# A change to a kernel

A Trainium2 kernel in Tile. Each change is traced through the code before it is run; then its result is given, and at the end why.

## The inputs

From the reference program:

~~~python
D_MODEL = 1024
BATCH = 1
SEQ = 256
DEPTH = 4
DEC_BATCH = 8
DEC_SEQ = 8
PAST_LEN = 2048
PAGE_SIZE = 128
F32 = jnp.float32
N_MIXERS = 4
N_META = 16
CHUNK = 128
EXPAND = 2
D_INNER = EXPAND * D_MODEL
NORM_EPS = 1e-6
L_LRU = (DEPTH + 3) // 4
L_S5 = (DEPTH + 2) // 4
L_RWKV = (DEPTH + 1) // 4
L_RET = DEPTH // 4
LRU_CONV_W = 4
LRU_BLOCKS = 16
LRU_BLOCK = D_INNER // LRU_BLOCKS
LRU_C = 8.0
S5_GROUP = 16
S5_GROUPS = D_INNER // S5_GROUP
S5_STATE = 64
RWKV_HEAD = 64
RWKV_HEADS = D_INNER // RWKV_HEAD
RWKV_DECAY_LORA = 64
RWKV_A_LORA = 64
RWKV_LN_EPS = 64e-5
RET_HEADS = 4
RET_DK = D_MODEL // RET_HEADS
RET_DV = D_INNER // RET_HEADS
ROPE_BASE = 10000.0
kernel_name = 'hybrid_lru_s5_rwkv7_retention_step'
~~~

## The kernel

This version passes the check below. Parts that the changes do not touch are left out, as marked.

~~~python
import itertools, math
from contextlib import ExitStack
import numpy as np
import concourse.bass as bass
import concourse.tile as tile
from concourse import mybir
from concourse._compat import with_exitstack
F32 = mybir.dt.float32
F32R = mybir.dt.float32r
AF = mybir.ActivationFunctionType
ALU = mybir.AluOpType
PSUM = bass.MemoryType.PSUM
DRAM = bass.MemoryType.DRAM
P = 128
# ... lines 15 to 18 left out
NS = 8
TS = 8
NSAM = NS * TS
NMETA = 16
NP = 272
N = NSAM + NP
EPS = 1e-6
LN_EPS = 64e-5
CB = 11
XP = NS * CB
XW = XP + 3 + NP
CW = XW - 3
NPAIR = 64
SN = 64
SC = 16
# ... lines 34 to 40 stand in the diff
NB = 384
HB = 32
LR_ = 64
NH = 4
DK = 256
DV = 512
# ... lines 47 to 67 left out
def layout(i):
    a = {}
    vec = Vecs()
    x = np.concatenate([i["x_sample"].reshape(NSAM, D), i["meta_tokens"], i["x_prompt"].reshape(-1, D)], axis=0)
# ... lines 72 to 83 left out
    vec.add("lam", part_cols(i["lru_lam"][0]))
# ... lines 85 to 92 left out
    def gn(t):
        return t.reshape(NPAIR, 2, SN).transpose(1, 2, 0).reshape(P, NPAIR)
    ldt = np.broadcast_to(i["s5_log_dt"][0][:, None], (2 * NPAIR, SN))
    a["l1_a"] = np.ascontiguousarray(np.stack([gn(ldt), gn(i["s5_a_re"][0]), gn(i["s5_a_im"][0])], axis=1))
    a["l1_b"] = np.ascontiguousarray(np.stack(
        [i[n][0].reshape(NPAIR, 2, SN, SC).transpose(1, 2, 0, 3).reshape(P, NPAIR, SC) for n in ("s5_b_re", "s5_b_im")], axis=2))
    a["l1_c"] = np.ascontiguousarray(np.stack(
        [i[n][0].reshape(NPAIR, 2, SC, SN).transpose(1, 3, 0, 2).reshape(P, NPAIR, SC) for n in ("s5_c_re", "s5_c_im")], axis=2))
    a["l1_d"] = np.ascontiguousarray(i["s5_d"][0].reshape(NPAIR, 2 * SC).T)
    a["l1_s"] = np.ascontiguousarray(np.stack(
        [i[n][0].reshape(NS, NPAIR, 2, SN).transpose(2, 3, 1, 0).reshape(P, NPAIR, NS) for n in ("state_s5_re", "state_s5_im")], axis=1))
# ... lines 104 to 122 left out
    same = np.tile((ti[:, None] // TS == ti[None] // TS).astype(np.float32), (1, 2))
    gm = np.stack([lower * same, lower, lower], axis=1)
    a["l2_gm"] = np.ascontiguousarray(np.concatenate([gm, gm], axis=0))
    bm = np.tile((ti[:, None] // TS == np.arange(NS)[None]).astype(np.float32), (2, 1))
    a["l2_bm"] = np.ascontiguousarray(np.concatenate([bm, np.tile(np.eye(2, dtype=np.float32), (P // 2, 1))], axis=1))
    keep = np.ones((P, N), np.float32)
    keep[:, 0:NSAM:TS] = 0.0
    keep[:, NSAM::CH] = 0.0
# ... lines 131 to 141 left out
def retention_consts():
    half = DK // 2
    inv = np.float32(10000.0) ** (-np.arange(half, dtype=np.float32) / np.float32(half))
    tok = np.concatenate([np.tile(np.arange(TS), NS), np.arange(NP)])
    seq = np.concatenate([np.repeat(np.arange(NS), TS), np.full(NP, NS)])
    pos = np.concatenate([PAST + tok[:NSAM], tok[NSAM:]]).astype(np.float32)
    ang = (pos[:, None] * inv[None]).astype(np.float32).T.astype(np.float64)
    cs = np.stack([np.cos(ang), np.sin(ang)], axis=1).astype(np.float32)
    mask = np.zeros((P, NH, NM), np.float32)
    dec = np.zeros((P, NH, 3), np.float32)
    qd = np.zeros((P, NH, NSAM), np.float32)
    for h, lg in enumerate(LOG_G):
        for (c0, n), o in zip(TILES, MOFF):
            keys, qs = np.arange(c0, c0 + n), np.arange(0 if c0 == 0 else c0, N)
            d = tok[None, qs] - tok[keys, None]
            ok = (seq[None, qs] == seq[keys, None]) & (d >= 0)
            mask[:n, h, o : o + len(qs)] = np.where(ok, np.exp(np.maximum(d, 0) * lg) / math.sqrt(DK), 0.0)
            last = np.where(seq[keys] < NS, TS - 1, NP - 1)
            dec[:n, h, MOFF.index(o)] = np.exp((last - tok[keys]) * lg) / math.sqrt(DK)
        qd[:, h] = np.exp((tok[:NSAM] + 1.0) * lg)[None]
    return np.ascontiguousarray(cs), mask, dec, qd
OUTS = [
# ... lines 164 to 166 left out
    ("s5", (P, 2, NPAIR, NS + 1)),
# ... lines 168 to 173 left out
def collect(r):
    y = r["y"].transpose(2, 1, 0).reshape(N, D)
    out = [y[NSAM + NMETA :].reshape(1, -1, D), y[:NSAM].reshape(NS, TS, D)]
    pr, sa = [], []
    def both(p, s):
        pr.append(p[None])
        sa.append(s[None])
    conv = r["lru_conv"].transpose(2, 3, 1, 0).reshape(NS + 1, 3, E)
    both(conv[NS:], conv[:NS])
    h = r["lru_h"].transpose(2, 1, 0).reshape(NS + 1, E)
    both(h[NS:], h[:NS])
    s5 = r["s5"].reshape(2, SN, 2, NPAIR, NS + 1).transpose(2, 4, 3, 0, 1).reshape(2, NS + 1, 2 * NPAIR, SN)
    both(s5[0, NS:], s5[0, :NS])
    both(s5[1, NS:], s5[1, :NS])
    sh = r["shift"].transpose(2, 1, 0).reshape(NS + 1, D)
    both(sh[NS:], sh[:NS])
    both(r["wkv_p"].reshape(2, HD, KE, HD).transpose(2, 0, 3, 1).reshape(1, 2 * KE, HD, HD),
         r["wkv_s"].reshape(2, HD, KE, NS, HD).transpose(3, 2, 0, 4, 1).reshape(NS, 2 * KE, HD, HD))
    both(r["ret_p"].transpose(0, 2, 1, 3).reshape(1, NH, DK, DV),
         r["ret_s"].transpose(1, 0, 3, 2, 4).reshape(NS, NH, DK, DV))
    return out + pr + sa
MUL, ADD, SUB = ALU.mult, ALU.add, ALU.subtract
# ... lines 196 to 225 left out
    def tile(self, shape, dtype, tag, name, bufs=None):
        return self.pool.tile(shape, dtype, tag=tag, name=name, bufs=self.n[tag])
def banks(k, **n):
# ... lines 229 to 231 left out
    k.ps = k.ps2 = Banks(k.psx.enter_context(k.tc.tile_pool(name="ps", bufs=1, space=PSUM)), n)
def make_ctx(ctx, tc, A, at):
    k = K()
    k.nc, k.tc, k.A = tc.nc, tc, A
# ... lines 236 to 248 left out
    nc.sync.dma_start(k.x[:, KD // 2 :], A["x"][:, KD // 2 :])
    nc.sync.dma_start(k.vec, A["vec"])
    nc.gpsimd.dma_start(k.ident, A["ident"])
    nc.gpsimd.memset(k.ones, 1.0)
    k.dram = ctx.enter_context(tc.tile_pool(name="dram", bufs=1, space=DRAM))
# ... lines 254 to 261 stand in the diff
            t = c.tile([P, 1], F32, name=f"b{len(k.cst)}")
            nc.gpsimd.memset(t, v)
            k.cst[v] = t
        return k.cst[v]
    k.bias = bias
# ... lines 267 to 273 left out
TABLES = {0: (AF.Exp, AF.Tanh), 3: (AF.Sqrt,), 5: (AF.Ln,), 6: (AF.Ln, AF.Exp), 9: (AF.Sin,), 18: (AF.Silu, AF.Tanh), 11: (AF.Gelu_apprx_tanh, AF.Tanh)}
def place_tables(nc):
    every = {f for s in TABLES.values() for f in s}
    for block in nc.main_func.blocks:
        ins = [i for i in block.instructions if i.engine == mybir.EngineType.Activation]
        uses = [(n, i.func) for n, i in enumerate(ins) if isinstance(i, mybir.InstActivation) and i.func in every]
        loads, have = {}, ()
        sets = {n: i.act_func_set_id for n, i in enumerate(ins) if isinstance(i, mybir.InstLoadActFuncSet)}
        at = 0
        for u, (n, f) in enumerate(uses):
# ... lines 284 to 286 left out
            if f in have:
                continue
            runs = {s: next((r for r, (_, g) in enumerate(uses[u:]) if g not in fs), len(uses)) for s, fs in TABLES.items()}
# ... lines 290 to 318 left out
def split_weight(k, st, eng=None, pool=None, bufs=2, tags=("whi", "wlo"), parts=None):
    hi, lo = parts or ((pool or k.wp).tile([P, 8, P], F32R, tag=t, name=t, bufs=bufs) for t in tags)
    hf, lf = (t.rearrange("p a b -> p (a b)")[:, : st.shape[1]] for t in (hi, lo))
    k.nc.scalar.copy(hf, st)
    n = st.shape[1]
    at = (0, 5 * n // 8, n) if eng == "both" else (0, n)
    for e, a, b in zip((k.nc.vector, k.nc.gpsimd) if eng == "both" else (eng or k.nc.vector,), at, at[1:]):
        e.tensor_tensor(lf[:, a:b], st[:, a:b], hf[:, a:b].bitcast(F32), op=ALU.subtract)
    return hi, lo
def weights_ahead(k, seq, first=1, place={}):
    raw = [load_weight(k, *seq[n][1:]) for n in range(2)]
    parts = []
    for n in range(len(seq)):
        if n + 2 < len(seq):
            raw.append(load_weight(k, *seq[n + 2][1:]))
        while len(parts) < min(n + 1 + (n >= first), len(seq)):
# ... lines 335 to 343 left out
        for _ in dense_steps(k, out, weight(k, w, m, b, n, eng=eng), xh, xl, b, n):
# ... lines 345 to 359 left out
def split(k, hi, lo, src, eng=None):
    k.nc.scalar.copy(hi, src)
    (eng or k.nc.vector).tensor_tensor(lo, src, hi.bitcast(F32), op=ALU.subtract)
def rstd_of(k, ms, scale, eps, name, load=True):
# ... lines 364 to 367 left out
    nc.scalar.activation(r, ms, AF.Ln, bias=k.bias(eps), scale=scale)
    nc.scalar.activation(r, r, AF.Exp, bias=0.0, scale=-0.5)
# ... lines 370 to 396 left out
    for j, _ in enumerate(pre_norm(k, l, pin)):
# ... lines 398 to 404 left out
        for _ in range(2 if j > 2 else 0):
# ... lines 406 to 408 left out
    for _ in behind:
# ... lines 410 to 472 left out
    nc.scalar.activation(ln, ms, AF.Ln, bias=k.bias(EPS), scale=1.0 / D)
    nc.scalar.activation(r, ln, AF.Exp, bias=0.0, scale=-0.5)
# ... lines 475 to 477 left out
        nc.scalar.activation(rr, ln, AF.Exp, bias=0.0, scale=-1.0)
# ... lines 479 to 483 left out
        for t, (src, f, kw) in zip((ln, ln, k.r), ((ms, AF.Relu, {}), (ln, AF.Ln, dict(bias=k.bias(EPS), scale=1.0 / D)), (ln, AF.Exp, dict(bias=0.0, scale=-0.5)))):
# ... lines 485 to 492 left out
    for eng, xs, zs, r_ in shares:
# ... lines 494 to 506 left out
def layer0(k, O, prep):
    nc, tc, A = k.nc, k.tc, k.A
# ... lines 509 to 511 left out
    for _ in pre_norm(k, 0):
        pass
    ws = k.ws
    with ExitStack() as ctx:
# ... lines 516 to 521 left out
        lam = V(k, "lam")
# ... lines 523 to 551 left out
        ab, bb, yh, yl = [], [], [], []
# ... lines 553 to 564 left out
        def conv(e_, u, pu):
            us = u[:, :XP].rearrange("p (b c) -> p b c", c=CB)
            nc.scalar.copy(us[:, :, 3:], seqs(pu[:, :NSAM]))
            nc.scalar.copy(u[:, XP + 3 :], pu[:, NSAM:])
            nc.gpsimd.tensor_copy(oc[:, e_, :NS], us[:, :, TS:])
            nc.gpsimd.tensor_copy(oc[:, e_, NS], u[:, XW - 3 :])
            xc = w2.tile([P, CW], F32, tag="xc", name="xc", bufs=LAG + 1)
            nc.scalar.activation(xc, u[:, :CW], AF.Identity, bias=V(k, "cb", e_), scale=V(k, "cw0", e_))
# ... lines 573 to 575 left out
        def gates(e_):
# ... lines 577 to 584 left out
            nc.scalar.activation(tr, pr, AF.Tanh, bias=hba[:, e_ : e_ + 1], scale=0.5)
            nc.scalar.activation(ti, pi, AF.Tanh, bias=hbx[:, e_ : e_ + 1], scale=0.5)
            ab.append(etile(f"a{e_}"))
            bb.append(etile(f"b{e_}"))
            nc.scalar.activation(ab[e_][:, 1:], tr, AF.Exp, bias=c4[:, e_ : e_ + 1], scale=c4[:, e_ : e_ + 1])
            nc.scalar.activation(tb[:, e_], tr, AF.Tanh, bias=c2[:, e_ : e_ + 1], scale=c2[:, e_ : e_ + 1])
            nc.vector.scalar_tensor_tensor(bb[e_][:, 1:], ti, 1.0, xc, op0=ALU.add, op1=ALU.mult)
            nc.vector.scalar_tensor_tensor(bb[e_][:, 1:], ab[e_][:, 1:], 1.0, bb[e_][:, 1:], op0=ALU.add, op1=ALU.mult)
            nc.gpsimd.memset(ab[e_][:, 0 : XP + 1 : CB], 0.0)
            yield
        for e_ in range(KE):
# ... lines 596 to 598 left out
            pu = k.ps.tile([P, 512], F32, tag="mm", name="pu")[:, :N]
            before = gates(e_ - LAG) if e_ >= LAG else iter(())
            for j, _ in enumerate(whole_steps(k, pu, next(ws), blocks(k.xn))):
# ... lines 602 to 605 left out
            conv(e_, us[e_], pu)
        pgs = [None] * KE
        def gate(e_, before=iter(())):
            pgs[e_] = k.ps.tile([P, 512], F32, tag="mm", name="pg")[:, :N]
            for j, _ in enumerate(whole_steps(k, pgs[e_], next(ws), blocks(k.xn))):
# ... lines 611 to 620 left out
        for j in range(4):
            tf = tb[:, 4 * j : 4 * j + 4].rearrange("p a b -> p (a b)")
            nc.scalar.activation(tf, tf, AF.Sqrt, bias=0.0, scale=0.25)
# ... lines 624 to 627 left out
        for e_ in range(KE):
            a_, b_ = ab[e_], bb[e_]
# ... lines 630 to 632 left out
            nc.gpsimd.tensor_copy(oh[:, e_, :NS], b_[:, TS : XP : CB])
# ... lines 634 to 637 left out
            hs = b_[:, 1 : 1 + XP].rearrange("p (b c) -> p b c", c=CB)[:, :, :TS]
            nc.vector.tensor_tensor(seqs(tg[:, :NSAM]), hs, seqs(tg[:, :NSAM]), op=ALU.mult)
            nc.vector.tensor_tensor(tg[:, NSAM:], b_[:, 1 + XP :], tg[:, NSAM:], op=ALU.mult)
# ... lines 641 to 643 left out
            if e_ + 4 < KE:
                gate(e_ + 4)
                continue
# ... lines 647 to 654 left out
        for _ in prep:
# ... lines 656 to 663 left out
def layer1_weights(k, pools):
    nc, tc, A = k.nc, k.tc, k.A
# ... lines 666 to 668 left out
    scratch = pe.tile([P, 2 * QP * P // NPAIR, NPAIR], F32, tag="vs", name="scratch")
    taken = [0]
    def small(name, n=1):
        taken[0] += n
        return scratch[:, taken[0] - 1] if n == 1 else scratch[:, taken[0] - n : taken[0]]
    def tt(o, a, b, op, eng=nc.vector):
        eng.tensor_tensor(o, a, b, op=op)
# ... lines 676 to 682 stand in the diff
    tt(mag, dt, are, MUL)
    nc.scalar.activation(mag, mag, AF.Exp, scale=0.25)
    tt(mag, mag, mag, MUL)
    tt(mag, mag, mag, MUL)
    tt(ang, dt, aim, MUL)
    lam = [None] + [small(f"lam{n}", 2) for n in range(1, 5)]
    magic = 1.5 * 2.0**23
    yield
    for n, (shift, off) in enumerate(((0.25, math.pi / 2), (0.0, 0.0))):
        kq, r = small(f"kq{n}"), small(f"rr{n}")
        nc.vector.tensor_scalar(kq, ang, 1.0 / (2 * math.pi), shift, op0=MUL, op1=ADD)
        nc.vector.tensor_scalar(kq, kq, magic, None, op0=ADD)
# ... lines 695 to 702 stand in the diff
        tt(t[2], xr, li, MUL, eng)
        tt(t[3], xi, lr, MUL, eng)
        for o in o_re:
            tt(o[0], o[1](t[0]), o[1](t[1]), SUB, eng)
        for o in o_im:
            tt(o[0], o[1](t[2]), o[1](t[3]), ADD, eng)
    one = lambda o: [(o, lambda x: x)]
    st = [small(f"st{n}") for n in range(4)]
# ... lines 711 to 718 stand in the diff
    l1m, den = small("l1m"), small("den")
    nc.vector.tensor_scalar(l1m, lam[1][:, 0], 1.0, None, op0=SUB)
    tt(den, are, are, MUL)
    tt(st[0], aim, aim, MUL)
    tt(den, den, st[0], ADD)
    nc.vector.reciprocal(den, den)
    tt(st[0], l1m, are, MUL)
    tt(st[1], lam[1][:, 1], aim, MUL)
    tt(st[0], st[0], st[1], ADD)
    tt(f[:, 0], st[0], den, MUL)
    tt(st[2], lam[1][:, 1], are, MUL)
    tt(st[3], l1m, aim, MUL)
    tt(st[2], st[2], st[3], SUB)
    tt(f[:, 1], st[2], den, MUL)
    yield
    G = pp.tile([P, 2, NPAIR, TC], F32, name="G")
    H = pp.tile([P, 2, NPAIR, TC], F32, name="H")
    nc.vector.tensor_copy(G[:, :, :, TC - 1], f)
    for s_ in range(TC - 1):
        cmul(one(G[:, 0, :, s_]), one(G[:, 1, :, s_]), lam[TC - 1 - s_][:, 0], lam[TC - 1 - s_][:, 1], f[:, 0], f[:, 1], st, nc.vector)
    for d_ in range(TC):
        nc.gpsimd.tensor_copy(H[:, :, :, d_], lam[d_ + 1])
    yield
    dcol = pp.tile([2 * SC, NPAIR], F32, name="dcol")
# ... lines 743 to 747 left out
    nc.gpsimd.dma_start(dK.rearrange("p (q a) b -> p q (a b)", a=QP),
                        bpad.rearrange("p a r g x -> p (a r g x)")[:, None].to_broadcast([P, NPAIR // QP, QP * SN]))
# ... lines 750 to 757 left out
    for q in range(NPAIR // QP):
        ps_ = slice(q * QP, (q + 1) * QP)
        b, c0 = bc_[q]
        if (q + 1) * QP < NPAIR:
            load(q + 1)
        c = pc.tile([P, QP, 2, 5, SC], F32, tag="c", name="c")
        vt = pc.tile([P, QP, 2, SC, TC], F32, tag="vt", name="vt")
        t = [pc.tile([P, QP, TC, SC], F32, tag=f"t{n}", name=f"t{n}") for n in range(2)]
        u = [pc.tile([P, QP, TC, SC], F32, tag=f"u{n}", name=f"u{n}") for n in range(2)]
        wide = [P, QP, TC, SC]
        def products(o, x, m, op, eng, t):
            tt(t[0], x[0][:, :, None].to_broadcast(wide), m[0][:, ps_, :, None].to_broadcast(wide), MUL, eng)
            tt(t[1], x[1][:, :, None].to_broadcast(wide), m[1][:, ps_, :, None].to_broadcast(wide), MUL, eng)
            tt(o, t[0], t[1], op, eng)
        products(vt[:, :, 0].rearrange("p q x s -> p q s x"), (b[:, :, 0], b[:, :, 1]), (G[:, 0], G[:, 1]), SUB, nc.vector, t)
        nc.gpsimd.tensor_scalar(c0[:, :, 1], c0[:, :, 1], -1.0, None, op0=MUL)
        nc.gpsimd.tensor_copy(c[:, :, :, 0], c0)
        products(c[:, :, 0, 1:], (c0[:, :, 0], c0[:, :, 1]), (H[:, 0], H[:, 1]), ADD, nc.gpsimd, u)
        yield
        products(vt[:, :, 1].rearrange("p q x s -> p q s x"), (b[:, :, 0], b[:, :, 1]), (G[:, 1], G[:, 0]), ADD, nc.vector, t)
        products(c[:, :, 1, 1:], (c0[:, :, 1], c0[:, :, 0]), (H[:, 0], H[:, 1]), SUB, nc.gpsimd, u)
# ... lines 779 to 785 left out
        for h in range(QP // 4):
# ... lines 787 to 789 left out
            nc.scalar.copy(vs[:, o0 + 4 * h : o0 + 4 * h + 4], pt.rearrange("p (a b) -> p a b", b=P))
            g = slice(h * SN, (h + 1) * SN)
            (nc.gpsimd.tensor_copy, nc.scalar.copy)[h](bpad[g, :, :, h, :], vt[g, :, :, :, TC - 1])
# ... lines 793 to 796 left out
        for j in range(QP):
            o = pk[: 2 * SC, j * SN : (j + 1) * SN]
            for ri in range(2):
                nc.tensor.matmul(o, bpad[:, j, ri].rearrange("p g x -> p (g x)"),
                                 c[:, j, ri, :4].rearrange("p d x -> p (d x)"), start=ri == 0, stop=ri == 1)
        nc.scalar.copy(kq, pk[: 2 * SC].rearrange("p (a b) -> p a b", b=SN))
        dd = pe.tile([2 * SC, QP, SC], F32, tag="dd", name="dd")
        tt(dd, eye[:, None, :].to_broadcast([2 * SC, QP, SC]), dcol[:, ps_, None].to_broadcast([2 * SC, QP, SC]), MUL, nc.gpsimd)
        tt(kq[:, :, :SC], kq[:, :, :SC], dd, ADD, nc.gpsimd)
        yield
        for gp in range(2):
            g = slice(gp * SN, (gp + 1) * SN)
            for ri in range(2):
                if o0 > 0:
                    nc.sync.dma_start(dV[g, (q - 1) * QP : (q + 1) * QP, ri], vs[ri * SN : (ri + 1) * SN, :, g])
        if k0 == 3 * QP:
            for gp in range(2):
                for s_ in range(TC):
                    r0, p4 = gp * SN + s_, slice((q - 3) * QP, (q + 1) * QP)
                    nc.sync.dma_start(dK[r0 : (gp + 1) * SN : TC, p4, s_ * SC :], ks[gp * SC : (gp + 1) * SC, :, : (TC - s_) * SC])
                    if s_ % 2:
                        yield
def layer1(k, O):
    nc, tc, A = k.nc, k.tc, k.A
# ... lines 821 to 826 left out
    pm = mid.enter_context(tc.tile_pool(name="l1mid", bufs=1))
    ws_in = weights_ahead(k, [("both" if m == 1 else None if 9 < m else nc.vector, A["l1_in"], m) for m in range(2 * KE)] +
                       [(nc.vector, A["l1_glu"], m) for m in range(2)], 2, {2: dict(pool=pm, bufs=1, tags=("Z2", "Z3"))})
# ... lines 830 to 836 left out
    def tt(o, a, b, op):
        nc.vector.tensor_tensor(o, a, b, op=op)
    du = dr.tile([NPAIR, 2 * SC, TC, NZ], F32, name="du")
    CP = 16
    dy = [dr.tile([TC, 2 * SC * CP, NC], F32, name=f"dy{n}") for n in range(NPAIR // CP)]
    sg = keep.tile([P, KE, N], F32, name="l1sg")
    hgb = keep.tile([P, KE], F32, name="hgb")
# ... lines 844 to 905 stand in the diff
            nc.sync.dma_start(vw, dV[:, q0 : q0 + 4])
            for ri in range(2):
                pv = k.ps2.tile([P, 512], F32, tag="aux", name="pv")[:, : 4 * NZ]
# ... lines 909 to 915 stand in the diff
    def back(p0):
        nc.scalar.dma_start(U[:, p0 : p0 + 4 * EB], du[p0 : p0 + 4 * EB].rearrange("q x s c -> (x s) q c"))
    k.nc = nc = InOrder(tc.nc, tc, ("tensor", "gpsimd", "scalar"))
    todo = {}
# ... lines 920 to 932 left out
            k.xn = k.xpool.enter_context(tc.tile_pool(name="xn1", bufs=1, side="right")).tile([P, KD, N], F32, name="x_n1")
            for j in range(KD):
                nc.vector.scalar_tensor_tensor(k.xn[:, j], k.x[:, j], V(k, "pre1", j), k.r, op0=MUL, op1=MUL)
        return whole_steps(k, out, w, blocks(k.xn))
    pw = powers()
    for e_ in range(KE):
        if e_ > 1:
# ... lines 940 to 956 stand in the diff
            for at, js in enumerate(((2, 6), (2, 6), (2, 6), (1, 4, 7))):
                todo.setdefault(e_ + 4 + at, {}).update((j, g) for j in js)
    def gate(e_, step):
        pg = k.ps.tile([P, 512], F32, tag="mm", name="pg1")[:, :N]
        for j, _ in enumerate(products(pg, next(ws_in), KE + e_)):
# ... lines 962 to 964 left out
        else:
            nc.scalar.activation(steps(sg[:, e_]), by_chunk(pg), AF.Tanh, scale=0.5)
            nc.vector.scalar_tensor_tensor(steps(sg[:, e_]), steps(sg[:, e_]), 1.0, by_chunk(pg), op0=ADD, op1=MUL)
    NQ = NPAIR // CP
    ws = []
    def load(q):
        ow = ot.tile([P, 4, 2, SN], F32, tag="ow", name="ow", bufs=5)
        tw = ot.tile([P, 4, SN], F32, tag="tw", name="tw")
        nc.sync.dma_start(ow, dO[:, q * 4 : (q + 1) * 4])
        nc.sync.dma_start(tw, dK[:, q * 4 : (q + 1) * 4])
        ws.append((ow, tw))
    def outputs(q):
        ys = w2.tile([P, CP * NC], F32, tag="ys", name="ys").rearrange("p (a c) -> p a c", c=NC)
        for h in range(CP // 4):
            py = k.ps2.tile([P, 512], F32, tag="aux", name="py")[:, : 4 * NZ]
            p0 = q * CP + 4 * h
            if p0 // 4 + 2 < NPAIR // 4:
# ... lines 982 to 998 stand in the diff
                eng = nc.sync
                eng.dma_start(dy[q][s_].rearrange("(q g x) c -> g x q c", g=2, x=SC)[gp], ys[r0 : r0 + SC])
    load(0)
    load(1)
    work = [outputs(q) for q in range(NQ)]
    def step(n):
        for _ in range(n):
            while work and next(work[0], work) is work:
# ... lines 1007 to 1026 left out
        for _ in y:
            pass
    k.xpool.close()
    nc.gpsimd.dma_start(O["s5"], so)
# ... lines 1031 to 1044 left out
    for e_ in range(KE + 1):
# ... lines 1046 to 1057 left out
        for m, o in enumerate(first):
# ... lines 1059 to 1065 left out
    for e_ in range(KE):
# ... lines 1067 to 1072 left out
        nc.scalar.activation(tg, pz, AF.Tanh, bias=hgb[:, e_ : e_ + 1], scale=0.5)
        nc.vector.scalar_tensor_tensor(sg[:, e_], tg, 1.0, sg[:, e_], op0=ADD, op1=MUL)
# ... lines 1075 to 1078 left out
def layer2(k, O):
    nc, tc, A = k.nc, k.tc, k.A
# ... lines 1081 to 1098 left out
    nc.vector.tensor_scalar(om, V(k, "r_k_a"), -1.0, 1.0, op0=MUL, op1=ADD)
    ss = [slice(0, HD), slice(HD, P)]
# ... lines 1101 to 1143 left out
    pw = ph.enter_context(tc.tile_pool(name="l2p1w", bufs=1))
    pb = ph.enter_context(tc.tile_pool(name="l2p1b", bufs=1))
# ... lines 1146 to 1148 left out
    kk, kp, cp, em, sa = (pb.tile([P, NB], F32, name=n) for n in ("kk", "kp", "cp", "em", "sa"))
    names = (("w", 1, AF.Tanh), ("a", 4, AF.Identity))
    w1 = il.tile([P, 2 * HB * HB], F32, tag="LT", name="w1s").rearrange("p (g j s r) -> p g j s r", j=KD, s=2, r=LR_)
    for s_, (n, mu, _) in enumerate(names):
# ... lines 1153 to 1157 left out
        for n, _, _ in names:
# ... lines 1159 to 1194 left out
    def invert(n):
        rows = slice(n * P, (n + 1) * P)
        LT = il.tile([P, 2 * HB * HB], F32, tag="LT", name="LT").rearrange("p (r k c) -> p r k c", k=2, c=HB)
        L, T = LT[:, :, 0], LT[:, :, 1]
# ... lines 1199 to 1213 left out
        nc.scalar.activation(L, L, AF.Copy, scale=half[:, :1])
        nc.sync.dma_start(dZ.rearrange("p u g j r c -> (p u g j) (r c)")[rows], LT.rearrange("p r k c -> p (r k c)"))
    def chain(p, pk_, pw_, pa_, pr_):
        ar, bk = AR[p % NF], BK[p % NF]
        def tl(name, bufs=1):
            return pw.tile([P, N], F32, tag=name, name=name, bufs=bufs)
# ... lines 1220 to 1224 left out
        nc.scalar.activation(lw, lw, AF.Ln, bias=1.0)
# ... lines 1226 to 1235 left out
        nc.scalar.activation(sg_, sg_, AF.Ln, bias=1.0)
# ... lines 1237 to 1311 left out
    for s_, (n, _, act) in enumerate(names):
# ... lines 1313 to 1321 left out
    for _ in product:
# ... lines 1323 to 1371 left out
        for j, _ in enumerate(made if n else range(KD)):
# ... lines 1373 to 1391 left out
    for _ in lane:
# ... lines 1393 to 1405 left out
    fx = right.enter_context(tc.tile_pool(name="l2fx", bufs=1, side="right"))
    NIN = 3
# ... lines 1408 to 1413 left out
    rw = twp.enter_context(tc.tile_pool(name="l2rw", bufs=NIN, side="right"))
    tw = twp.enter_context(tc.tile_pool(name="l2tw", bufs=2, side="right"))
    yh, yl = [None] * KE, [None] * KE
    st = {}
    def load(p):
# ... lines 1419 to 1421 left out
        s.P = rw.tile([P, NB + CH + N], F32, tag="P", name="Pr", bufs=NIN + 1)
        s.L = rw.tile([P, NU, HB], F32, tag="L", name="L21", bufs=2)
        s.Z = rw.tile([P, NU, CH], F32, tag="Z", name="Zr", bufs=NIN + 1)
# ... lines 1425 to 1442 left out
    def before(p, x=None):
# ... lines 1444 to 1449 left out
        ab = Ab[p % 2]
        for hp in range(2):
            nc.gpsimd.tensor_copy(ab[ss[hp], :, hp], s.A0[ss[hp]].rearrange("p w (b t) -> p b w t", t=TS))
        for _ in range(3):
# ... lines 1454 to 1475 left out
        for _ in range(3):
# ... lines 1477 to 1498 left out
    def recur(p):
# ... lines 1500 to 1503 left out
        for u in range(NU):
# ... lines 1505 to 1511 left out
            if u > 1:
                py = [s.Y[h, u * CH : (u + 1) * CH] for h in ss]
# ... lines 1514 to 1539 left out
            py = [s.Y[h, u * CH : (u + 1) * CH] for h in ss]
# ... lines 1541 to 1548 left out
        for _ in range(NT - 3 * NU):
# ... lines 1550 to 1566 left out
    def after(p):
        s = st.pop(p)
        def halves(tag):
            return [tw.tile([P, N], F32R, tag=tag + t, name=tag + t, bufs=1) for t in "hl"]
# ... lines 1571 to 1579 left out
        pm = k.ps.tile([P, 512], F32, tag="ln", name="pm")[:, :N]
        nc.tensor.matmul(pm, less, cl, start=True, stop=False)
        nc.tensor.matmul(pm, less, ch, start=False, stop=True)
# ... lines 1583 to 1636 left out
    for i, (w, p, xh, xl) in enumerate(items):
# ... lines 1638 to 1647 left out
        lane, turns = (lanes[0], (1, 2)) if i < 11 else (lanes[1], (0, int(i == 12)))
        for _ in range(turns[0]):
# ... lines 1650 to 1654 left out
        for j, _ in enumerate(dense_steps(k, out, parts[i], xh, xl)):
            if j % 4 == 3 and steps_ and next(steps_[0], steps_) is steps_:
                steps_.pop(0)
        for _ in range(turns[1]):
# ... lines 1659 to 1661 left out
        for _ in g:
# ... lines 1663 to 1722 left out
    for i, _ in enumerate(after(KE - 1)):
# ... lines 1724 to 1726 left out
        for _ in range(PLAN["tail"][i]):
# ... lines 1728 to 1733 left out
        for _ in g:
            pass
    for j in range(2):
        for _ in dense_steps(k, pz[3], W[KE + 6 + j], yh, yl, 8 * j):
# ... lines 1738 to 1746 left out
def layer3(k, O):
    nc, tc, A = k.nc, k.tc, k.A
# ... lines 1749 to 1751 left out
    dKS = dr.tile([NH, NSAM, 4, DK], F32, name="dKS")
    dVS = dr.tile([NH, NSAM, 4, DV], F32, name="dVS")
    ep = ctx.enter_context(tc.tile_pool(name="l3e", bufs=1))
    yh = [ep.tile([P, N], F32R, name=f"y3h{e}") for e in range(KE)]
    yl = [ep.tile([P, N], F32R, name=f"y3l{e}") for e in range(KE)]
    mid = ExitStack()
    fx = mid.enter_context(tc.tile_pool(name="l3fx", bufs=1))
    hw = mid.enter_context(tc.tile_pool(name="l3hw", bufs=2))
    h1 = mid.enter_context(tc.tile_pool(name="l3h1", bufs=1))
# ... lines 1761 to 1767 stand in the diff
    cs = fx.tile([P, 2, N], F32, name="cs3")
    dec = fx.tile([P, NH, 3], F32, name="dec")
    qd = fx.tile([P, NH, NSAM], F32, name="qd")
    nc.sync.dma_start(cs, A["l3_cs"])
    nc.sync.dma_start(dec, A["l3_dec"])
    nc.sync.dma_start(qd, A["l3_qd"])
    prs = [k.ps.tile([P, 512], F32, tag="mm", name="pr3")[:, :N] for _ in range(2)]
    first, third = weight(k, A["l3_k"], 0), load_weight(k, A["l3_q"], 0)
    staggered(k, 3, lambda x: dense_steps(k, prs[0], first, *x), lambda x: dense_steps(k, prs[1], weight(k, A["l3_k"], 1, eng="both"), *x))
    xh, xl = blocks_of(k)
    given = [(prs.pop(0), None), (prs.pop(0), None), (None, split_weight(k, third, pool=h1, bufs=1, tags=("po", "VS")))]
    def roped(w, h, o, eng):
        t = [h1.tile([P, N], F32, tag=f"ro{n}", name=f"ro{n}") for n in range(2)]
        for n in range(2):
# ... lines 1782 to 1788 left out
            if n == 1:
                eng.tensor_tensor(o[:, 0], o[:, 0], t[0], op=SUB)
                eng.tensor_tensor(o[:, 1], o[:, 1], t[1], op=ADD)
            yield
    def halves(name, shape, src, eng=None):
        out = [hw.tile(shape, F32R, tag=name + t, name=name + t, bufs=1) for t in "hl"]
        split(k, *out, src, eng)
# ... lines 1796 to 1800 left out
    def keys(h):
# ... lines 1802 to 1806 left out
        return kr, krs, q, halves("qs", [P, 2, N], q)
# ... lines 1808 to 1817 left out
    def run(g, n=None):
        while n != 0:
# ... lines 1820 to 1824 left out
    states, begun, rest = {}, [], []
    def load(i):
        if i not in states and i < NH * NS:
            states[i] = sp.tile([P, 2, DV], F32, tag="s3", name="s3")
            nc.sync.dma_start(states[i], A["l3_s"][i // NS, i % NS])
    def normed(h, ts, acc, sq):
        ms = k.ps.tile([P, 512], F32, tag=("y0", "aux")[h + 1 == NH], name="ms3")[:, :N]
        for e, t in enumerate((acc, sq)):
# ... lines 1833 to 1836 left out
            nc.gpsimd.tensor_tensor(ts[e], ts[e], r, op=MUL)
            split(k, yh[m], yl[m], ts[e])
    nxt, vw = run(keys(0)), None
    for h in range(NH):
        kr, krs, q, qp = nxt
# ... lines 1842 to 1848 stand in the diff
            for d in range(2):
                nc.tensor.transpose(pt[:w, d * P : (d + 1) * P], kr[:, d, c0 : c0 + w], k.ident)
            t = k.sm.tile([P, N], F32, tag="xn", name="kwt")[:w, :DK]
            nc.vector.tensor_scalar(t, pt[:w], dec[:w, h, n : n + 1], None, op0=MUL)
            split(k, kw[:w, n, 0], kw[:w, n, 1], t, nc.gpsimd)
        pv = [k.ps.tile([P, DV], F32, tag="Y", name=f"pv3{n}") for n in range(3)]
        for c in range(KD // 2):
# ... lines 1856 to 1859 left out
            else:
# ... lines 1861 to 1864 left out
                ms = slice(MOFF[n], MOFF[n] + N - c0)
# ... lines 1866 to 1873 left out
            for j in range(2):
                kk = 2 * c + j
                first, last = kk == 0, kk == KD - 1
                for n, (c0, w) in enumerate(TILES):
                    t = slice(c0, c0 + w)
                    nc.tensor.matmul(pv[n][:w], xh[kk][:, t], lo[:, j], start=first, stop=False)
                    nc.tensor.matmul(pv[n][:w], xl[kk][:, t], hi[:, j], start=False, stop=False)
                    nc.tensor.matmul(pv[n][:w], xh[kk][:, t], hi[:, j], start=False, stop=last)
# ... lines 1882 to 1884 left out
        for n, (c0, w) in enumerate(TILES):
            split(k, v[:w, n, 0], v[:w, n, 1], pv[n][:w])
        VS = h1.tile([P, 2, DV], F32R, tag="VS", name="VS")
        nc.gpsimd.dma_start(dKS[h].rearrange("t (r s) c -> t r (s c)", s=2),
                            kw[:NSAM, 0].bitcast(F32).rearrange("t s c -> t (s c)")[:, None].to_broadcast([NSAM, 2, 2 * DK]))
        for s_ in range(2):
            nc.gpsimd.dma_start(dVS[h, :, 2 * s_ : 2 * s_ + 2], v[:NSAM, 0, s_].bitcast(F32)[:, None].to_broadcast([NSAM, 2, DV]))
# ... lines 1892 to 1895 left out
        for e in range(4):
            for n, (c0, w) in enumerate(TILES):
                three(pY[e][:, c0:], [v[:w, n, t, e * P : (e + 1) * P] for t in range(2)], [t[:w, MOFF[n] : MOFF[n] + N - c0] for t in sc], n == 0, False)
        po = h1.tile([P, 2, DV], F32, tag="po", name="po")
        for d in range(2):
            pp = k.ps.tile([P, DV], F32, tag=("y0", "aux")[d], name="pp")
            for n, (c0, w) in enumerate(TILES):
                r = slice(NSAM, w) if n == 0 else slice(0, w)
                three(pp, [kw[r, n, t, d * P : (d + 1) * P] for t in range(2)], [v[r, n, t] for t in range(2)], n == 0, n == 2)
            nc.scalar.copy(po[:, d], pp)
        nc.gpsimd.dma_start(O["ret_p"][h], po)
        gg, kg = gates(h), keys(h + 1) if h + 1 < NH else iter(())
        def read(b):
# ... lines 1909 to 1915 stand in the diff
            if b + LA < NS:
                load(i + LA)
            if b + 1 < NS:
                read(b + 1)
            s = states.pop(i)
            for d in range(2):
                pn = k.ps.tile([P, DV], F32, tag="aux", name="pn")
                nc.tensor.matmul(pn, KS[:, b, d * P : (d + 1) * P], VS[:, b // 4], start=True, stop=True)
                nc.vector.scalar_tensor_tensor(s[:, d], s[:, d], math.exp(TS * LOG_G[h]), pn, op0=MUL, op1=ADD)
            nc.gpsimd.dma_start(O["ret_s"][h, b], s)
            if b + 2 == NS:
                y0 = h1.tile([P, 2, DV], F32, tag="po", name="y0")[:QW, 0]
                nc.scalar.copy(y0, read.py0)
            if b == NS - 1:
# ... lines 1930 to 1935 left out
                for e in range(4):
                    sq = k.sm.tile([P, N], F32, tag="sq", name="sq") if e else acc
                    nc.scalar.square(sq, pY[e])
                    if 0 < e < 3:
                        (nc.vector if h + 1 == NH else nc.gpsimd).tensor_tensor(acc, acc, sq, op=ADD)
# ... lines 1941 to 1955 left out
            if b + 2 == NS:
                for e in range(4):
                    nc.tensor.matmul(pY[e][:, :NSAM], y0[:, e * P : (e + 1) * P], k.ident[:QW, :NSAM], start=False, stop=True)
# ... lines 1959 to 1983 left out
def build(ctx, tc, A, O, at, layers=4):
    k = make_ctx(ctx, tc, A, at)
    with ExitStack() as pre:
        pools = [pre.enter_context(tc.tile_pool(name=f"l1pre{n}", bufs=b)) for n, b in enumerate((1, 1, 1))]
# ... lines 1988 to 2007 left out
~~~

## The check

Each version is built for the chip and then run in the instruction-level simulator with its race detector on. The run must end, and the outputs must be finite and agree with the reference within bounds. A version can fail by a data race, a semaphore race, a deadlock, NaN or inf, wrong values, a read of memory that it has not written, or a refusal by the build. The simulator fills memory that was never written with NaN and refuses most reads of bytes that still belong to an earlier tile. Tile gives a tile its slot at its first write; tiles of one tag take their slots in the order in which the code first writes them, while other ready work may be reordered; a deadlock over slots is found when the kernel is built. The race detector takes semaphore waits and drains, with what follows from them, as order. Queue order serves between TensorE's matmuls and transposes, except in the row-tile case below; on another engine it does not order a compute instruction's write after an earlier compute instruction's read, whatever the distance. It also counts as data races, when nothing orders them, two engines on one PSUM bank and 32-partition quadrant, reads included; two matmuls from different row tiles of one tiling mode into one bank and quadrant; and two Pool instructions in which different Q7 cores both read or both write the same 16 partitions, the cores being counted from each operand's start partition. A wait on an engine's compute instruction covers its earlier compute instructions. Most reads of SBUF or PSUM bytes last written under another tensor's name are refused, padding included.

## Change 1, to the kernel above

~~~diff
--- before.py
+++ after.py
@@ -34,7 +34,7 @@
 TC = 4
 NC = N // TC
 NCP = NP // TC
-NZ = 3 * NS + NCP
+NZ = 2 * NS + NCP
 HD = 64
 CH = 64
 NU = 6
@@ -254,8 +254,9 @@
     k.dV = k.dram.tile([P, NPAIR, 2, SN], F32, name="dV")
     k.dO = k.dram.tile([P, NPAIR, 2, SN], F32, name="dO")
     k.dK = k.dram.tile([P, NPAIR, SN], F32, name="dK")
-    k.LR = c.tile([P, 2, NPAIR], F32, name="LR")
+    k.LR = c.tile([P, NPAIR], F32, name="LR")
     k.LI = c.tile([P, 2, NPAIR], F32, name="LI")
+    k.UW = c.tile([P, 3, NPAIR], F32, name="UW")
     k.cst = {}
     def bias(v):
         if v not in k.cst:
@@ -676,7 +677,7 @@
     a3 = small("a3", 3)
     nc.sync.dma_start(a3, A["l1_a"])
     are, aim = a3[:, 1], a3[:, 2]
-    dt, mag, ang = small("dt"), small("mag"), small("ang")
+    dt, ang, mag = small("dt"), small("ang"), k.UW[:, 2]
     nc.scalar.activation(dt, a3[:, 0], AF.Exp, scale=1.0 / 64)
     for _ in range(6):
         tt(dt, dt, dt, MUL)
@@ -695,8 +696,8 @@
         nc.vector.tensor_scalar(kq, kq, magic, None, op0=SUB)
         nc.vector.scalar_tensor_tensor(r, kq, -6.28125, ang, op0=MUL, op1=ADD)
         nc.vector.scalar_tensor_tensor(r, kq, -(2 * math.pi - 6.28125), r, op0=MUL, op1=ADD)
-        nc.scalar.activation(r, r, AF.Sin, bias=k.bias(off))
-        tt(lam[1][:, n], mag, r, MUL)
+        nc.scalar.activation(k.UW[:, n], r, AF.Sin, bias=k.bias(off))
+        tt(lam[1][:, n], mag, k.UW[:, n], MUL)
     def cmul(o_re, o_im, xr, xi, lr, li, t, eng):
         tt(t[0], xr, lr, MUL, eng)
         tt(t[1], xi, li, MUL, eng)
@@ -711,8 +712,7 @@
     for n, (x_, y_) in ((2, (1, 1)), (3, (2, 1)), (4, (2, 2))):
         cmul(one(lam[n][:, 0]), one(lam[n][:, 1]), lam[x_][:, 0], lam[x_][:, 1], lam[y_][:, 0], lam[y_][:, 1], st, nc.vector)
     LR, LI = k.LR, k.LI
-    nc.vector.tensor_copy(LR[:, 0], lam[4][:, 0])
-    nc.vector.tensor_copy(LR[:, 1], lam[4][:, 0])
+    nc.vector.tensor_copy(LR, lam[4][:, 0])
     nc.vector.tensor_scalar(LI[:, 0], lam[4][:, 1], -1.0, None, op0=MUL)
     nc.vector.tensor_copy(LI[:, 1], lam[4][:, 1])
     f = small("f", 2)
@@ -844,62 +844,102 @@
     nc.vector.tensor_scalar(hgb, V(k, "glub"), 0.5, None, op0=ALU.mult)
     so = keep.tile([P, 2, NPAIR, NS + 1], F32, name="so")
     U = pm.tile([P, NPAIR, NZ], F32, name="U")
-    Z = [pm.tile([P, 2, NPAIR // 4, NZ + 1], F32, tag=f"Z{h}", name=f"Z{h}") for h in range(4)]
-    s0 = pm.tile([P, 2, NPAIR, NS], F32, name="s0")
-    nc.sync.dma_start(s0, A["l1_s"])
+    NG = NCP // 4
+    Z = [pm.tile([P, 4, 2, NPAIR // 4, NG + 1], F32, tag=f"Z{h}", name=f"Z{h}") for h in range(4)]
+    ZS = [pm.tile([P, 2, 2, NPAIR // 4, NS], F32, name=f"ZS{h}") for h in range(4)]
     EB = 4
     HP = NPAIR // 4
+    for h in range(4):
+        nc.sync.dma_start(ZS[h][:, 0], A["l1_s"][:, :, h * HP : (h + 1) * HP])
     groups = [slice(gp * SN, (gp + 1) * SN) for gp in range(2)]
     few, many = (0, 0, 0, 1, 0, 0, 0, 0), (0, 1, 0, 1, 0, 1, 0, 0)
     DUE = [(0,) * 8] * 2 + [many, few] * 5 + [many] * 4
     ot = mid.enter_context(tc.tile_pool(name="l1t", bufs=4))
-    ta_, tb2 = (pm.tile([P, 2, HP, (NZ - 3 * NS) // 4], F32, name=f"scan_{n}") for n in "ab")
-    L = pm.tile([P, 6, 3, NPAIR], F32, name="lams")
-    LR, LI = {1: k.LR[:, 0]}, {1: k.LI}
+    ta_, tb2 = (pm.tile([P, 2, HP, NG], F32, name=f"scan_{n}") for n in "ab")
+    L = pm.tile([P, 2, 3, NPAIR], F32, name="lams")
+    LR, LI = {1: k.LR}, {1: k.LI}
+    CS = pm.tile([P, 2, NPAIR, NG], F32, name="turns")
+    RD = pm.tile([P, HP, NG], F32, name="decays")
+    nc.gpsimd.memset(RD[:, :, 0], 0.0)
     def powers():
-        tt = nc.gpsimd.tensor_tensor
+        tt = nc.vector.tensor_tensor
         both = lambda x: x[:, None, :].to_broadcast([P, 2, NPAIR])
-        for n, (m, by) in enumerate(((2, 1), (3, 1), (4, 1), (8, 4), (12, 4), (16, 4))):
+        for n, m in enumerate((2, 3)):
             LR[m], LI[m] = L[:, n, 0], L[:, n, 1:]
             t = [x.rearrange("p a b c -> p (a b c)")[:, : 2 * NPAIR].rearrange("p (r q) -> p r q", r=2) for x in (ta_, tb2)]
-            tt(t[0][:, 0], LR[m - by], LR[by], op=MUL)
-            tt(t[1][:, 0], LI[m - by][:, 0], LI[by][:, 0], op=MUL)
+            tt(t[0][:, 0], LR[m - 1], LR[1], op=MUL)
+            tt(t[1][:, 0], LI[m - 1][:, 0], LI[1][:, 0], op=MUL)
             tt(LR[m], t[0][:, 0], t[1][:, 0], op=SUB)
-            tt(t[0], both(LR[m - by]), LI[by], op=MUL)
-            tt(t[1], LI[m - by], both(LR[by]), op=MUL)
+            tt(t[0], both(LR[m - 1]), LI[1], op=MUL)
+            tt(t[1], LI[m - 1], both(LR[1]), op=MUL)
             tt(LI[m], t[0], t[1], op=ADD)
+            yield
+        w, r = k.UW[:, :2], k.UW[:, 2]
+        c, s_ = w[:, 0], w[:, 1]
+        t, t1 = (x.rearrange("p a b c -> p (a b c)")[:, : 2 * NPAIR].rearrange("p (r q) -> p r q", r=2) for x in (ta_, tb2))
+        def unit():
+            tt(t, w, w, op=MUL)
+            tt(t[:, 0], t[:, 0], t[:, 1], op=ADD)
+            nc.vector.tensor_scalar(t[:, 0], t[:, 0], -0.5, 1.5, op0=MUL, op1=ADD)
+            tt(w, w, both(t[:, 0]), op=MUL)
+        unit()
+        for _ in range(4):
+            tt(t, w, w, op=MUL)
+            nc.vector.scalar_tensor_tensor(s_, s_, 2.0, c, op0=MUL, op1=MUL)
+            tt(c, t[:, 0], t[:, 1], op=SUB)
+            tt(r, r, r, op=MUL)
+            yield
+        unit()
+        nc.gpsimd.memset(CS[:, 0, :, 0], 1.0)
+        nc.gpsimd.memset(CS[:, 1, :, 0], 0.0)
+        nc.gpsimd.tensor_copy(CS[:, :, :, 1], w)
+        yield
+        m = 1
+        while m < NG - 1:
+            n = min(m, NG - 1 - m)
+            x = CS[:, :, :, 1 : 1 + n]
+            wm = [CS[:, i, :, m, None].to_broadcast([P, NPAIR, n]) for i in range(2)]
+            t, t1 = (t_.rearrange("p a b c -> p (a b c)")[:, : NPAIR * n].rearrange("p (q n) -> p q n", n=n) for t_ in (ta_, tb2))
+            for o, (i, j), op in ((0, (0, 1), SUB), (1, (1, 0), ADD)):
+                tt(t, x[:, 0], wm[i], op=MUL)
+                tt(t1, x[:, 1], wm[j], op=MUL)
+                tt(CS[:, o, :, m + 1 : m + 1 + n], t, t1, op=op)
+            m += n
             yield
     def scan(h):
         hs = slice(h * HP, (h + 1) * HP)
-        sa, Zh = s0[:, :, hs], Z[h]
+        zs = [ZS[h][:, j] for j in range(2)] + [so[:, :, hs, :NS]]
+        nc.gpsimd.tensor_copy(RD[:, :, 1:], k.UW[:, 2, hs, None].to_broadcast([P, HP, NG - 1]))
+        zp = [Z[h][:, j + 1, :, :, :NG] for j in range(3)] + [Z[h][:, 0, :, :, 1:]]
         def advance(dst, src, n, by=1):
             lr = LR[by][:, None, hs, None].to_broadcast([P, 2, HP, n])
             li = LI[by][:, :, hs, None].to_broadcast([P, 2, HP, n])
-            ta, tb_ = (t[:, :, :, :n] for t in (ta_, tb2))
-            tt(ta, Zh[:, :, :, src], lr, MUL)
-            tt(tb_, Zh[:, ::-1, :, src], li, MUL)
+            ta, tb_ = (t.rearrange("p a b c -> p (a b c)")[:, : 2 * HP * n].rearrange("p (a b c) -> p a b c", a=2, b=HP) for t in (ta_, tb2))
+            tt(ta, src, lr, MUL)
+            tt(tb_, src[:, ::-1], li, MUL)
             tt(ta, ta, tb_, ADD)
-            tt(Zh[:, :, :, dst], Zh[:, :, :, dst], ta, ADD)
-        nc.vector.tensor_copy(Zh[:, :, :, 0 : 3 * NS : 3], sa)
-        advance(slice(1, 3 * NS, 3), slice(0, 3 * NS, 3), NS)
-        advance(slice(2, 3 * NS, 3), slice(1, 3 * NS, 3), NS)
-        b0, ng = 3 * NS, (NZ - 3 * NS) // 4
-        for j in range(2, 5):
-            advance(slice(b0 + j, NZ + 1, 4), slice(b0 + j - 1, NZ + 1, 4), ng)
-        n4 = ng // 4
-        for j in range(2, 5):
-            advance(slice(b0 + 4 * j, b0 + 16 * n4 + 1, 16), slice(b0 + 4 * j - 4, b0 + 16 * n4, 16), n4, 4)
-        for g in range(1, n4):
-            advance(slice(b0 + 16 * g + 16, b0 + 16 * g + 17), slice(b0 + 16 * g, b0 + 16 * g + 1), 1, 16)
-        for j in range(1, 4):
-            advance(slice(b0 + 16 + 4 * j, b0 + 16 * n4, 16), slice(b0 + 16, b0 + 16 * n4, 16), n4 - 1, 4 * j)
-        for g in range(4 * n4, ng):
-            advance(slice(b0 + 4 * g + 4, b0 + 4 * g + 5), slice(b0 + 4 * g, b0 + 4 * g + 1), 1, 4)
-        src = slice(b0 + 4, NZ, 4)
-        for j in range(1, 4):
-            advance(slice(b0 + 4 + j, NZ + 1, 4), src, ng - 1, j)
-        nc.vector.tensor_copy(so[:, :, hs, :NS], Zh[:, :, :, 2 : 3 * NS : 3])
-        nc.vector.tensor_copy(so[:, :, hs, NS], Zh[:, :, :, NZ])
+            tt(dst, dst, ta, ADD)
+        for j in range(2):
+            advance(zs[j + 1], zs[j], NS)
+        for j in range(3):
+            advance(zp[j + 1], zp[j], NG)
+        C, S = (CS[:, i, None, hs].to_broadcast([P, 2, HP, NG]) for i in range(2))
+        e = zp[3]
+        tt(ta_, e, C, MUL)
+        tt(tb2, e[:, ::-1], S, MUL)
+        tt(ta_[:, 0], ta_[:, 0], tb2[:, 0], ADD)
+        tt(ta_[:, 1], ta_[:, 1], tb2[:, 1], SUB)
+        d = RD.rearrange("p q g -> p (q g)")
+        for i in range(2):
+            x = ta_[:, i].rearrange("p q g -> p (q g)")
+            nc.vector.tensor_tensor_scan(tb2[:, i].rearrange("p q g -> p (q g)"), d, x, 0.0, op0=MUL, op1=ADD)
+        tt(e, tb2, C, MUL)
+        tt(ta_, tb2[:, ::-1], S, MUL)
+        tt(e[:, 0], e[:, 0], ta_[:, 0], SUB)
+        tt(e[:, 1], e[:, 1], ta_[:, 1], ADD)
+        for j in range(3):
+            advance(zp[j][:, :, :, 1:], e[:, :, :, : NG - 1], NG - 1, j + 1)
+        nc.gpsimd.tensor_copy(so[:, :, hs, NS], e[:, :, :, NG - 1])
     def states(p0):
         for q0 in range(p0, p0 + 4 * EB, 4):
             vw = ot.tile([P, 4, 2, SN], F32, tag="ow", name="vw", bufs=5)
@@ -909,7 +949,13 @@
                 for j in range(4):
                     for g in groups:
                         nc.tensor.matmul(pv[g, j * NZ : (j + 1) * NZ], vw[g, j, ri], U[g, q0 + j], start=True, stop=True)
-                nc.scalar.copy(Z[q0 // HP][:, ri, q0 % HP : q0 % HP + 4, 1:], pv.rearrange("p (a b) -> p a b", b=NZ))
+                pv = pv.rearrange("p (a b) -> p a b", b=NZ)
+                h, qs = q0 // HP, slice(q0 % HP, q0 % HP + 4)
+                nc.scalar.copy(ZS[h][:, 1, ri, qs], pv[:, :, :NS])
+                nc.scalar.copy(so[:, ri, q0 : q0 + 4, :NS], pv[:, :, NS : 2 * NS])
+                own = pv[:, :, 2 * NS :].rearrange("p a (j g) -> p a j g", j=4)
+                nc.scalar.copy(Z[h][:, 1:, ri, qs, :NG].rearrange("p j a g -> p a j g"), own[:, :, :3])
+                nc.scalar.copy(Z[h][:, 0, ri, qs, 1:], own[:, :, 3])
                 yield
         if (p0 + 4 * EB) % HP == 0:
             scan(p0 // HP)
@@ -940,17 +986,15 @@
             next(pw, None)
             nc = k.nc
         if e_ == 3:
-            for t in Z:
-                nc.gpsimd.memset(t[:, :, :, 0], 0.0)
+            for h in range(4):
+                nc.gpsimd.memset(Z[h][:, 0, :, :, 0], 0.0)
         pu = pus[e_] if e_ < 2 else k.ps.tile([P, 512], F32, tag="mm", name="pu1")[:, :N]
         step = between(e_)
         for j, _ in enumerate(() if e_ < 2 else products(pu, third if e_ == 2 else next(ws_in), e_)):
             step(j)
         u = w2.tile([P, CP * NC], F32, tag="ys", name="u1")[:, : TC * NZ].rearrange("p (s c) -> p s c", s=TC)
-        nc.gpsimd.memset(u[:, :, 2 : 3 * NS : 3], 0.0)
-        nc.scalar.copy(u[:, :, : 3 * NS].rearrange("p s (b h) -> p b h s", h=3)[:, :, :2, :],
-                       pu[:, :NSAM].rearrange("p (b h s) -> p b h s", h=2, s=TC))
-        nc.scalar.copy(u[:, :, 3 * NS :].rearrange("p s q -> p q s"), pu[:, NSAM:].rearrange("p (q s) -> p q s", s=TC))
+        nc.scalar.copy(u[:, :, : 2 * NS].rearrange("p s (h b) -> p b h s", h=2), pu[:, :NSAM].rearrange("p (b h s) -> p b h s", h=2, s=TC))
+        nc.scalar.copy(u[:, :, 2 * NS :].rearrange("p s (j g) -> p g j s", j=4), pu[:, NSAM:].rearrange("p (g j s) -> p g j s", j=4, s=TC))
         nc.scalar.dma_start(du[4 * e_ : 4 * e_ + 4].rearrange("q x s c -> (q x) (s c)"), u.rearrange("p s c -> p (s c)"))
         if e_ % EB == EB - 1:
             g = states(4 * (e_ + 1 - EB))
@@ -982,17 +1026,21 @@
                 load(p0 // 4 + 2)
             ow, tw = ws[p0 // 4]
             for j in range(4):
-                z = Z[p0 // HP][:, :, p0 % HP + j, :NZ]
-                for n, (w, x) in enumerate(((tw[:, j], U[:, p0 + j]), (ow[:, j, 0], z[:, 0]), (ow[:, j, 1], z[:, 1]))):
+                q_ = p0 % HP + j
+                for n, w in enumerate((tw[:, j], ow[:, j, 0], ow[:, j, 1])):
                     for g in groups:
-                        nc.tensor.matmul(py[g, j * NZ : (j + 1) * NZ], w[g], x[g], start=n == 0, stop=n == 2)
+                        o = py[g, j * NZ : (j + 1) * NZ]
+                        if n == 0:
+                            nc.tensor.matmul(o, w[g], U[g, p0 + j], start=True, stop=False)
+                            continue
+                        nc.tensor.matmul(o[:, : 2 * NS].rearrange("p (h b) -> p h b", h=2), w[g], ZS[p0 // HP][g, :, n - 1, q_], start=False, stop=n == 2)
+                        nc.tensor.matmul(o[:, 2 * NS :].rearrange("p (j g) -> p j g", j=4), w[g], Z[p0 // HP][g, :, n - 1, q_, :NG], start=False, stop=n == 2)
                 if j % 2:
                     yield
             pv = py.rearrange("p (a c) -> p a c", c=NZ)
             yv = ys[:, 4 * h : 4 * h + 4]
-            nc.scalar.copy(yv[:, :, : 2 * NS].rearrange("p a (b h) -> p a b h", h=2),
-                           pv[:, :, : 3 * NS].rearrange("p a (b h) -> p a b h", h=3)[:, :, :, :2])
-            nc.scalar.copy(yv[:, :, 2 * NS :], pv[:, :, 3 * NS :])
+            nc.scalar.copy(yv[:, :, : 2 * NS].rearrange("p a (b h) -> p a h b", h=2), pv[:, :, : 2 * NS].rearrange("p a (h b) -> p a h b", h=2))
+            nc.scalar.copy(yv[:, :, 2 * NS :].rearrange("p a (g j) -> p a j g", j=4), pv[:, :, 2 * NS :].rearrange("p a (j g) -> p a j g", j=4))
         for gp in range(2):
             for s_ in range(TC):
                 r0 = gp * SN + s_ * SC
@@ -1761,7 +1809,7 @@
     sp = mid.enter_context(tc.tile_pool(name="l3s", bufs=LA + 2))
     banks(k, mm=2, Y=4, aux=1, y0=1)
     QW = NSAM + TS
-    qs = fx.tile([P, 2, NS * (QW + TS)], F32, name="qs")
+    qs = fx.tile([P, 2, NS * QW], F32, name="qs")
     KS = fx.tile([P, NS, DK], F32R, name="KS")
     nc.gpsimd.memset(qs, 0.0)
     nc.gpsimd.memset(KS.bitcast(F32), 0.0)
@@ -1842,7 +1890,7 @@
         mask = hw.tile([P, NM], F32, tag="mask", name="mask", bufs=1)
         nc.sync.dma_start(mask, A["l3_mask"][:, h])
         for d in range(2):
-            nc.gpsimd.tensor_tensor(qs[:, d].rearrange("p (b c) -> p b c", c=QW + TS)[:, :, :TS], *(t.rearrange("p (b c) -> p b c", c=TS) for t in (q[:, d, :NSAM], qd[:, h])), op=MUL)
+            nc.gpsimd.tensor_tensor(qs[:, d].rearrange("p (b c) -> p b c", c=QW)[:, :, :TS], *(t.rearrange("p (b c) -> p b c", c=TS) for t in (q[:, d, :NSAM], qd[:, h])), op=MUL)
         kw = hw.tile([P, 3, 2, DK], F32R, tag="kw", name="kw", bufs=1)
         for n, (c0, w) in enumerate(TILES):
             pt = k.ps.tile([P, 512], F32, tag=("aux", "y0")[n % 2], name="pkt")[:, :DK]
@@ -1909,7 +1957,7 @@
             if b == 0:
                 read.py0 = k.ps.tile([P, DV], F32, tag="y0", name="py0")[:QW]
             for d in range(2):
-                nc.tensor.matmul(read.py0, qs[:, d, b * QW : (b + 1) * QW], states[h * NS + b][:, d], start=b + d == 0, stop=b + d == NS)
+                nc.tensor.matmul(read.py0, qs[:, d, b * NSAM : b * NSAM + QW], states[h * NS + b][:, d], start=b + d == 0, stop=b + d == NS)
         read(0)
         for b in range(NS):
             i = h * NS + b
~~~

### Trace

1. Hunks in order.
   - NZ goes from 3*NS+NCP = 92 to 2*NS+NCP = 84.
   - `k.LR` becomes [P, 64], and `k.UW` [P, 3, 64] is new.
   - `mag` moves to `k.UW[:, 2]`, and the Sin results go to `k.UW[:, 0:2]`.
   - LR gets a single copy of lam[4].
   - Layer 1 gets a new Z layout [P,4,2,16,18], ZS, CS, RD, a longer `powers()` and a rewritten `scan`.
   - `states` gets four copies out of `pv`.
   - The main loop memsets Z column 0 of j=0, and the `u` column order changes.
   - `outputs` uses five matmul operands per pair and half.
   - In layer 3, `qs` shrinks to 576 columns, with write stride 72 and read stride 64.

2. Sizes. NCP = 272/4 = 68 and NG = 17. `pm` per partition, old: U 23552, Z 4·11904, s0 4096, scan tiles 4352, L 4608, which is 84224 B. New: U 21504, Z 4·9216 = 36864, ZS 4·2048 = 8192, scan tiles 4352, L 1536, CS 8704, RD 1088, which is 82240 B. The constant pool gains 512 B. While `pm` is open the sum falls, so there is no space question there. Weight tiles under tags Z2 and Z3 need 4096 B, under Z's 9216 B.

3. Do the UW bytes have a writer before they are read? `tt(mag, dt, are, MUL)` and the two squarings write UW[:, 2]. `nc.scalar.activation(k.UW[:, n], r, AF.Sin, ...)` writes cos for n=0 and sin for n=1. Both stand in `layer1_weights`, ahead of `powers`. lam[1] is still mag·cos and mag·sin. Written.

4. Column order of `u`. Samples go to `(h b)`: half h of sample b lands in column 8h+b. Prompt tokens `(g j s)` land in column 16 + 17j + g. 16+68 = 84, so every column is written and the removed memset leaves no hole. The DMA through `du` to U carries 84 columns on both sides.

5. `states`: 4·84 = 336 fp32 columns fit one bank. `ZS[h][:, 1, ri, qs]` takes columns 0..7, `so[..., :NS]` takes 8..15, `Z[h][:, 1:, ...:NG]` takes j=0..2, and `Z[h][:, 0, ri, qs, 1:]` takes j=3. Shapes are [P,4,8], [P,4,8], [P,4,3,17] and [P,4,17] on both sides. ScalarE may read PSUM. Z column 17 of j=1..3 is never written; is it read? Every use there slices `:NG`, so it is not.

6. `outputs`. The n=0 matmul has start=True over all 84 columns of o, so the bits are set there; n=1 and n=2 add into 16 and 68 columns. Starting j=1 clears bits on j=0's finished columns but not the data, as the Trainium skill's PSUM page states. The state before chunk (j,g) is Z[:, j, ..., g], and for a sample half it is ZS[:, h]. The copies to `yv` restore the `(b h)` and `(g j)` orders. The column orders are right.

7. Algebra of `scan`. The three advances give group ends e. Multiplying by the conjugate of w^g gives (re·C + im·S, im·C − re·S). The scan uses r, with RD = 0 at each pair's first column, over 16·17 = 272 elements. Rotating back gives (re·C − im·S, im·C + re·S). Four squarings make angle and radius the 16th power of lam[1], which is 4 chunks of 4 tokens. The algebra holds, provided CS columns 0..16 exist when scan reads them.

8. When is CS filled? `powers` yields twice in `for n, m in enumerate((2, 3))`, four times in the doublings, and once after `nc.gpsimd.tensor_copy(CS[:, :, :, 1], w)`. In the while loop m goes 1, 2, 4, 8, which is four more. By call:
   - calls 1–2: LR and LI;
   - calls 3–6: doublings;
   - call 7: columns 0 and 1;
   - call 8: column 2;
   - call 9: columns 3, 4;
   - call 10: columns 5..8;
   - call 11: columns 9..16.

   Eleven calls are needed where the old code needed six. The printed driver is `next(pw, None)` under `if e_ > 1:`, one call per e_: e_=2 is call 1, e_=10 is call 9, e_=12 is call 11.

9. When does scan(0) run? `states(0)` is made at e_=3. Its loop is four q0 by two ri with a yield each, so 8 yields, and the ninth `next` reaches `scan(p0 // HP)` since 16 % 16 == 0. The schedule `((2, 6), (2, 6), (2, 6), (1, 4, 7))` with key `e_ + 4 + at` gives two calls at keys 7, 8 and 9 and three at key 10. The ninth is key 10, j=7. The body of `between` is left out; by the call `step = between(e_)` the key is read as e_ itself.

10. At that point e_=10 and nine calls to `powers` have been made, so CS holds columns 0..4. Does scan read further? `C, S = (CS[:, i, None, hs].to_broadcast([P, 2, HP, NG]) ...)` and `tt(ta_, e, C, MUL)` read all 17 columns. Columns 5..16 of CS have no writer yet in program order. Tile draws dependencies from accesses already traced, so the later writes at e_=11 and e_=12 become writes after this read, not before it. The old code finished its six calls at e_=7, ahead of the same scan; nothing printed moved the scan or added calls.

11. What do those bytes hold? CS lives in `l1mid`, opened in layer 1 after layer 0 closed its own pools. The bytes either belonged to an earlier tile, which the simulator refuses, or were never written and are NaN. Scans 1 to 3 come at keys 14, 18 and 22, after call 11, and are sound; r was complete at call 6.

12. Remaining: `powers` scratch is 64·8 = 512 of 544 elements, and the `advance` views take 256, 512 and 544, all inside. For `qs`, block b is written at 72b and the window is 64b..64b+72, so it sits at column 8b. Block b−1 ends at 72b−64 ≤ 64b, and block b+1 starts at 72b+72 ≥ 64b+72. The last window ends at 520 < 576. Only the zeros and the own block are in view.

13. Weighing: the algebra, shapes and space close. A fault stands: scan(0) reads CS columns 5..16 two generator calls too early, on every schedule, given that the unseen `between` uses its argument as the key and makes no extra `next(pw)`. The forecast is a refused read of unwritten or stale bytes at `tt(ta_, e, C, MUL)`; NaN further on is the second form.

Verdict before the run: it reads memory that it has not written, or goes out of bounds (chance of passing: 24 in 100).

### Result

The version read memory that it had not written, or went out of bounds.

~~~text
RuntimeError: Attempt to read data for sbuf tensor turns_2601 (id: 413) accessed memory that's potentially conflicting with
  - b9_945 (line 552, id: 174)
  - yh7_1645 (line 552, id: 287)
  - yl13_1817 (line 552, id: 314)
~~~

## Why change 1 failed

Another version passed the same check. Against the failing version:

~~~diff
--- before.py
+++ after.py
@@ -983,7 +983,8 @@
     pw = powers()
     for e_ in range(KE):
         if e_ > 1:
-            next(pw, None)
+            for _ in range(2):
+                next(pw, None)
             nc = k.nc
         if e_ == 3:
             for h in range(4):
@@ -1033,7 +1034,7 @@
                         if n == 0:
                             nc.tensor.matmul(o, w[g], U[g, p0 + j], start=True, stop=False)
                             continue
-                        nc.tensor.matmul(o[:, : 2 * NS].rearrange("p (h b) -> p h b", h=2), w[g], ZS[p0 // HP][g, :, n - 1, q_], start=False, stop=n == 2)
+                        nc.tensor.matmul(o[:, : 2 * NS].rearrange("p (h b) -> p h b", h=2), w[g], ZS[p0 // HP][g, :, n - 1, q_], start=False, stop=False)
                         nc.tensor.matmul(o[:, 2 * NS :].rearrange("p (j g) -> p j g", j=4), w[g], Z[p0 // HP][g, :, n - 1, q_, :NG], start=False, stop=n == 2)
                 if j % 2:
                     yield
~~~

The message reports a read of `turns_2601`, the tile `CS`, whose bytes still carried `b9_945`, `yh7_1645` and `yl13_1817`, names built in layer 0.

`powers()` now needs eleven `next` calls: two for `LR`/`LI`, four doublings, one for columns 0 and 1, then four for column 2, columns 3–4, 5–8 and 9–16. `next(pw, None)` under `if e_ > 1:` gives one call per `e_`, so the eleventh comes at `e_` = 12. By `todo.setdefault(e_ + 4 + at, ...)`, the ninth step of `states(0)`, which enters `scan(0)`, falls at key 10. Only nine calls have been made by then, and columns 5..16 have no writer. The first reader is likely `tt(ta_, e, C, MUL)`; the message names no instruction, and the body of `between` is left out.

The deciding rule, that a read of bytes still belonging to an earlier tile is refused, comes from the check and the message.

`for _ in range(2):` around `next(pw, None)` brings call 11 to `e_` = 7, the first key at which `states(0)` is stepped. That cures the fault: the tables are complete before the scan. In the kernel before the change, six calls sufficed and also ended at `e_` = 7.

A chip (not run) would be harmed: the code issues the read ahead of its writes, so stale bytes would serve as rotation factors.

The trace in hindsight. The forecast was right. Steps 8 to 10 decided it: eleven calls needed, nine made by `e_` = 10, and all 17 columns read by `C` and `S`. The recount agrees: 2 + 4 + 1 + 4 = 11, and the ninth scheduled step falls at key 10, j = 7. Step 9 rested on left-out lines, taking the key of `todo` as `e_`; the result fits that reading but does not print it. Step 11 left open whether the bytes were stale or NaN; the message settles that they belonged to earlier tiles. The passing version supports steps 7 and 12, whose algebra and `qs` windows it keeps unchanged.

To carry over. When a table is built by a generator that a loop advances a fixed number of times per trip, and a change adds yields to it, recount the calls needed against the trip on which the first reader runs.
